# A change to a kernel

A Trainium2 kernel in raw Bass. Each change is traced through the code before it is run; then its result is given, and at the end why.

## The inputs

From the reference program:

~~~python
D_MODEL = 1024
BATCH = 1
SEQ = 256
DEPTH = 2
CHUNK = 64
Q_BLOCK = 128
N_A_LAYERS = DEPTH // 2
N_B_LAYERS = DEPTH - N_A_LAYERS
CONV_WIDTH = 31
D_FF = 4 * D_MODEL
N_HEADS = 8
QK_NOPE_DIM = 128
QK_ROPE_DIM = 64
QK_HEAD_DIM = QK_NOPE_DIM + QK_ROPE_DIM
V_HEAD_DIM = 128
Q_LORA_RANK = 384
KV_LORA_RANK = 256
ROPE_BASE = 10000.0
RMS_EPS = 1e-6
LN_EPS = 1e-5
HEAD_DIM = 64
ROPE_DIM = HEAD_DIM // 4
ROPE_THETA = 500000.0
N_FOX_HEADS = 8
N_DSA_HEADS = 8
N_MOBA_HEADS = D_MODEL // HEAD_DIM
DSA_KV_RANK = 128
DSA_NOPE_DIM = HEAD_DIM - ROPE_DIM
DSA_V_DIM = HEAD_DIM
N_IDX_HEADS = 4
IDX_DIM = 64
DSA_TOPK_MAX = 256
MOBA_BLOCK = 256
MOBA_TOPB_MAX = 3
D_FF_2 = 2816
CONV_WIDTH_2 = 3
MOBA_Q_CHUNK = 16
EPS = 1e-6
N_EVEN = (DEPTH + 1) // 2
N_ODD = DEPTH // 2
FOX_WIDTH = N_FOX_HEADS * HEAD_DIM
DSA_WIDTH = N_DSA_HEADS * HEAD_DIM
EVEN_IN_DIM = sum(EVEN_SIZES)
ODD_IN_DIM = 3 * N_MOBA_HEADS * HEAD_DIM
_drawn_inputs = setup_inputs
def setup_inputs(seed=0):
    out = dict(first_inputs(seed))
    for name, value in second_inputs(seed + 1).items():
        if name != "x":
            out[name + "_2"] = value
    return out
def setup_inputs(seed=0):
    import zlib
    import numpy as np
    out = dict(_drawn_inputs(seed))
    spreads = {}
    factors = {'conv_b_pw1': 2.865,
     'conv_ln_b': 2.749,
     'mla_q_norm_g': 3.315,
     'attn_norm_2': 8.0,
     'ffn_norm_2': 8.0,
     'final_norm_2': 2.91,
     'b_fox_f_2': 5.232,
     'g_ckv_2': 8.0,
     'w_uk_2': 2.951,
     'conv_b_2': 8.0}
    for name, (base, spread) in spreads.items():
        noise = np.random.default_rng([zlib.crc32(name.encode()), seed]).standard_normal(out[name].shape)
        drawn = base * np.exp(spread * noise) if base else spread * noise
        out[name] = __import__('jax').numpy.asarray(drawn.astype(out[name].dtype))
    for name, factor in factors.items():
        out[name] = (out[name] * factor).astype(out[name].dtype)
    return out
~~~

## The kernel

This version passes the check below. Parts that the changes do not touch are left out, as marked.

~~~python
from contextlib import ExitStack
import numpy as np
import concourse.bass as bass
from concourse import mybir
P = 128
D = 1024
T = 256
DC = D // P
TT = T // P
D_FF = 4096
FC = D_FF // P
# ... lines 12 to 17 stand in the diff
Q_RANK, KV_RANK = 384, 256
MOBA_HEADS = 16
HD = 64
ROPE2 = 16
IDX_HEADS = 4
TOPK = T // 4
CHUNK = 64
UNIT = 4096
HALF = UNIT // 2
SW = 256.0
SX = 4.0
SF = 1.0
INV = 1.0 / (SW * SX)
INVF = 1.0 / (SW * SF)
RMS_EPS = 1e-6
LN_EPS = 1e-5
MASKED = -1e30
TAKEN = -3e38
RING = 4
# ... lines 37 to 39 left out
SPAN = P + T
F32 = mybir.dt.float32
F16 = mybir.dt.float16
# ... lines 43 to 45 left out
STREAM = [("pw1", 4), ("pw2", 2), ("ff1_0", 8), ("ff2_0", 8), ("kv", 1), ("dq", 1), ("ukv", 1), ("uq", 2),
          ("wo", 2), ("ff1_1", 8), ("ff2_1", 8), ("even", 6), ("oute", 2), ("up_0", 11), ("down_0", 8),
          ("odd", 6), ("outo", 2), ("up_1", 11), ("down_1", 8)]
FIRST = {}
UNITS = 0
for _name, _n in STREAM:
    FIRST[_name] = UNITS
    UNITS += _n
HALVES = 2 * UNITS
USED = {2 * FIRST["kv"] + 1: 3 * D - HALF, 2 * FIRST["dq"] + 1: 3 * D - HALF, 2 * FIRST["uq"]: 5 * Q_RANK,
        2 * FIRST["uq"] + 1: 5 * Q_RANK, 2 * FIRST["uq"] + 2: 2 * Q_RANK, 2 * FIRST["uq"] + 3: 1,
        2 * FIRST["even"] + 2: D + DC * (HEADS + IDX_HEADS), 2 * FIRST["even"] + 3: 1}
QUARTER = HALF // 4
SPREAD = {"mla": (1, 2 * FIRST["uq"] + 5, 2), "even": (0, 2 * FIRST["even"] + 12, 4), "moba": (0, 2 * FIRST["odd"] + 13, 3)}
def spread(kind, step, last):
    first, g, halves = SPREAD[kind]
    n = step - first
# ... lines 63 to 70 stand in the diff
VCOLS = 0
# ... lines 72 to 78 stand in the diff
for _name, _n in CONSTANTS:
    CCOL[_name] = CCOLS
    CCOLS += _n
NORMS = [("mix_pre_0", DC), ("mix_post_0", DC), ("ffn_pre_0", DC), ("ffn_post_0", DC), ("mix_pre_1", DC),
         ("kv_norm", KV_RANK // P), ("q_norm", Q_RANK // P), ("mix_post_1", DC), ("ffn_pre_1", DC),
         ("ffn_post_1", DC), ("attn_0", DC), ("g_ckv", 1), ("ffn2_0", DC), ("attn_1", DC), ("ffn2_1", DC),
         ("final", DC)]
NORM_AT = {}
NORM_CHUNKS = dict(NORMS)
for _i, (_name, _n) in enumerate(NORMS):
    NORM_AT[_name] = _i
def _starts(names):
    at, found = 0, {}
    for name in names:
        found[name] = at
        at += NORM_CHUNKS.get(name, DC)
    return found
LATE = ("ffn_pre_0", "mix_pre_1", "ffn_pre_1", "attn_0", "ffn2_0", "attn_1", "ffn2_1")
LATE_ADDED = ("ffn2_0", "attn_1", "ffn2_1")
POSTS = ("mix_post_0", "ffn_post_0", "mix_post_1", "ffn_post_1")
SCALE_AT = _starts(["mix_pre_0", "kv_norm", "q_norm", "g_ckv"])
# ... lines 100 to 111 stand in the diff
    c = np.zeros((P, CCOLS), np.float32)
    def put(name, value):
# ... lines 114 to 119 stand in the diff
        m = np.where(allowed, 0.0, MASKED)
        return np.concatenate([m[:P, :P], m[P:, :]], axis=1)
    put("mla_mask", spans(k // CHUNK <= q // CHUNK))
    put("causal", spans(k <= q))
    d = np.arange(P)
# ... lines 125 to 134 left out
    ang = np.arange(T, dtype=np.float32)[None, :] * inv[d % half][:, None]
    put("cos", np.cos(ang))
    put("sin", np.sin(ang) * np.where(d % ROPE < half, -1.0, 1.0)[:, None])
    put("upto", np.concatenate([(np.arange(P)[:, None] + t * P <= k) for t in range(TT)], axis=1))
    pick = np.zeros((P, HEADS))
    pick[0:HEADS] = pick[32:32 + HEADS] = np.eye(HEADS) * HD ** 0.5
# ... lines 141 to 147 stand in the diff
    return c
def conformer_mla_fox_dsa_moba_kernel(nc, w_stream, vec_dram, const_dram, x_dram, pos_dram, out_dram):
    with ExitStack() as ctx:
        def sb(name, shape, dt=F32):
            return ctx.enter_context(nc.sbuf_tensor(name, shape, dt))
        def sem(name):
            return ctx.enter_context(nc.semaphore(name))
        staged = sb("staged", [P, 2, UNIT])
        w_hi = sb("w_hi", [P, 2, UNIT], F16)
        w_lo = sb("w_lo", [P, 2, UNIT], F16)
        vec = sb("vec", [P, VCOLS])
# ... lines 159 to 163 left out
        x_hi = sb("x_hi", [P, DC, T], F16)
        x_lo = sb("x_lo", [P, DC, T], F16)
        f_hi = sb("f_hi", [P, FC, T], F16)
        f_lo = sb("f_lo", [P, FC, T], F16)
        qT = sb("qT", [P, 12, T])
        kT = sb("kT", [P, 9, T])
        val = f_lo[:, FC // 2:, :].rearrange("p c t -> p (c t)").bitcast(F32).rearrange("p (t d) -> p t d", t=TT)
        stat = sb("stat", [P, 5, T])
        tmp = sb("tmp", [P, 4, T])
# ... lines 173 to 177 left out
        probs = sb("probs", [P, 3, SPAN])
        probsT = sb("probsT", [P, 2, SPAN])
        peak = sb("peak", [P, 2, 8])
        idx = sb("idx", [P, 2, SPAN])
# ... lines 182 to 187 left out
        decay_q = xn
        decay_k = sb("decay_k", [P, T])
        ckvt = sb("ckvt", [P, TT, P])
# ... lines 191 to 205 stand in the diff
            return vec[:, VCOL[name] + i:VCOL[name] + i + n]
        def k(name, n=None):
            n = n or dict(CONSTANTS)[name]
            return cst[:, CCOL[name]:CCOL[name] + n]
# ... lines 210 to 212 left out
        landed = [sem("landed_0"), sem("landed_1")]
        hi_split = sem("hi_split")
        lo_split = sem("lo_split")
        squared = sem("squared")
# ... lines 217 to 234 stand in the diff
        normed_rows = sem("normed_rows")
        x_hi_ready = sem("x_hi_ready")
        x_lo_ready = sem("x_lo_ready")
        act_step = sem("act_step")
        dve_step = sem("dve_step")
        h_ready = {n: sem(f"h_ready_{n}") for n in ("mix_0", "ffn_0", "mix_1", "ffn_1", "oute", "down_0",
                                                   "outo", "down_1")}
        product = {n: sem(f"{n}_product") for n, _ in STREAM}
        drained = {n: sem(f"{n}_drained") for n, _ in STREAM if n not in h_ready}
# ... lines 244 to 248 left out
        stored = sem("stored")
        glu = sem("glu")
        conv_ready = sem("conv_ready")
# ... lines 252 to 258 stand in the diff
        f_lo_ready = [sem(f"f_lo_ready_{i}") for i in range(2)]
        g_first = [sem(f"g_first_{i}") for i in range(2)]
        g_normed = [sem(f"g_normed_{i}") for i in range(2)]
# ... lines 262 to 310 left out
        KINDS = {
            "mla": dict(heads=HEADS, latent=HEADS, terms=mla_terms, mask=lambda hd: k("mla_mask"), pair=False,
                        scale=float(NOPE + ROPE) ** -0.5, v=lambda hd, t: val[:, t, P * hd:P * hd + P]),
# ... lines 314 to 316 left out
            "moba": dict(heads=MOBA_HEADS, latent=MOBA_HEADS, terms=moba_terms, mask=lambda hd: k("causal"), pair=True,
                         scale=HD ** -0.5, v=lambda hd, t: val[:, t, HD * hd:HD * hd + HD]),
# ... lines 319 to 344 left out
        def _(sp):
            sp.dma_start(h[:], x_dram).then_inc(x_loaded, 16)
            early = CCOL["mla_mask"]
            sp.dma_start(cst[:, 0:early], const_dram[:, 0:early]).then_inc(loaded, 16)
            sp.dma_start(vec[:], vec_dram).then_inc(loaded, 16)
            def load(u, s):
                sp.dma_start(staged[:, s:s + 1, :], w_stream[bass.ds(u, 1)].rearrange("u p n -> p u n")).then_inc(
                    landed[s], 16)
            for e in range(2):
                half = slice(HALF * e, HALF * e + HALF)
                sp.dma_start(staged[:, 0, half], w_stream[0, :, half]).then_inc((landed_early, landed[0])[e], 16)
            load(1, 1)
            sp.dma_start(cst[:, early:], const_dram[:, early:]).then_inc(late_loaded, 16)
            sp.dma_start(posi[:], pos_dram).then_inc(late_loaded, 16)
            def stream(first, end, columns):
                def unit(i, u):
                    sp.wait_ge(lo_split, i * 4 + (2 * u - 2))
                    sp.dma_start(staged[:, u % 2:u % 2 + 1, 0:columns],
                                 w_stream[bass.ds(i * 2 + u, 1), :, 0:columns].rearrange("u p n -> p u n")).then_inc(
                        landed[u % 2], 16)
                with sp.Fori(0, (end - first) // 2) as i:
                    unit(i, first)
# ... lines 367 to 373 stand in the diff
                at = down + dict(STREAM)[f"down_{layer}"]
                stream(down, at, D_FF2)
            for c in range(DC):
                sp.wait_ge(out_written, c + 1)
                sp.dma_start(out_dram[:, c, :], xn[:, c, :]).then_inc(stored, 16)
            sp.wait_ge(stored, 16 * DC)
        @block.tensor
        def _(pe):
            def weights(s, o, n):
                return w_hi[:, s, o:o + n], w_lo[:, s, o:o + n]
            def features(out, s, o, kc, xh, xl, fresh=None):
                for c in range(kc):
                    if fresh:
                        fresh(c)
                    wh, wl = weights(s, o + P * c, P)
                    pe.matmul(out, wh, xh[:, c, :], start=(c == 0), stop=False)
                    pe.matmul(out, wh, xl[:, c, :], start=False, stop=False)
                    last = pe.matmul(out, wl, xh[:, c, :], start=False, stop=(c == kc - 1))
                return last
            def part(name, s, first, end, kc, xh, xl, c):
# ... lines 394 to 418 left out
            def arrived(g):
                pe.wait_ge(lo_split, g + 1)
# ... lines 421 to 467 left out
            def linear(name, per_unit, xh, xl, fresh=None, done=0):
                u0 = FIRST[name]
                n = 0
                for u in range(u0, u0 + dict(STREAM)[name]):
                    for j in range(per_unit):
                        if n >= done:
                            if j in (0, (per_unit + 1) // 2) or n == done:
                                arrived(2 * u + (j >= (per_unit + 1) // 2))
                            features(ps[:, bank(name, n), 0:T], u % 2, j * DC * P, DC, xh, xl,
                                     fresh if n == 0 else None).then_inc(product[name], 1)
                        n += 1
# ... lines 479 to 485 left out
            def attention(kind, start=0, stop=None, behind=None):
# ... lines 487 to 490 left out
                for i in range(start, length(kind) + BEHIND_LAG[kind] if behind else stop or length(kind)):
# ... lines 492 to 514 left out
                    if 0 <= hd < H:
# ... lines 516 to 531 left out
                        pe.matmul(o[:, P:T], spec["v"](hd, 1), pT[:, T:SPAN], start=False, stop=True).then_inc(s["out"], 1)
                    hd = i - OUT_LAG - UP_LAG
                    if latent <= hd < H:
# ... lines 535 to 539 left out
                        pe.matmul(ps[r:r + 64, c % 2, 0:T], v("w_uv2", HD * (hd - latent), HD), tmp[:, hd % 2, :], start=True,
                                  stop=True).then_inc(o_up, 1)
            pe.wait_ge(dve_step, 2)
            keep_warm(7)
            pe.wait_ge(loaded, 32)
# ... lines 545 to 578 stand in the diff
            last.then_inc(ln_summed, 1)
            keep_warm(9)
            together("pw2", 3, x_hi, x_lo, normed("layer_norm"))
            linear("pw2", 4, x_hi, x_lo, done=3)
            sums("mix_post_0")
            keep_warm(9)
            def mlp(layer):
                one, two = f"ff1_{layer}", f"ff2_{layer}"
                u0 = FIRST[one]
                def hidden_chunk(i, n):
                    s, j = n // 4, n % 4
                    if j % 2 == 0:
                        pe.wait_ge(lo_split, i * 4 + (2 * (u0 + s) + j // 2 + 1))
                    wait_from(pe, drained[one], i * 8 + (n + 1 - RING))
                    features(ps[:, n % RING, 0:T], (u0 + s) % 2, j * DC * P, DC, x_hi, x_lo).then_inc(product[one], 1)
# ... lines 594 to 600 left out
                pe.wait_ge(drained[one], FC - RING + 2)
# ... lines 602 to 766 left out
            def glu_mlp(layer):
                up, down = f"up_{layer}", f"down_{layer}"
                u0, units = FIRST[up], dict(STREAM)[up]
                def unit(i, s):
                    for j in range(2):
# ... lines 772 to 774 left out
                        first = isinstance(i, int) and i == 0 and n == 0
# ... lines 776 to 832 left out
        def _(act):
# ... lines 834 to 843 left out
            def quarter(g, q):
                o = HALF * (g % 2) + QUARTER * q
                act.wait_ge(landed[g // 2 % 2], 16 * (g // 4 + 1))
                ins = act.activation(w_hi[:, g // 2 % 2, o:o + QUARTER], staged[:, g // 2 % 2, o:o + QUARTER], ACT.Copy,
                                     scale=SW)
# ... lines 849 to 854 left out
            def root(name):
                late = name in LATE
                act.wait_ge(summed, NORM_AT[name] + 1)
                act.activation(stat[:, 0, :], STAT, ACT.Sqrt, bias=k("input_eps" if late else "rms_eps"),
                               scale=(INV ** -2 if late else 1.0) / (P * NORM_CHUNKS[name])).then_inc(rooted, 1)
            def begin(name, dst, ready, i, c, ahead=0):
                act.wait_ge(ready, i * 2 + (c + 1 + ahead))
                at = bass.ds(i * 2 + c, 1)
                act.activation(dst[:, at, :], h[:, at, :], ACT.Copy,
                               scale=vec[:, bass.ds(i * 2 + (VCOL["kv_in" if name == "mix_pre_1" else name] + c), 1)]
# ... lines 865 to 890 left out
            def attention(kind, start=0, stop=None):
                spec, s = KINDS[kind], A[kind]
                H, latent = spec["heads"], spec["latent"]
                for i in range(start, stop or length(kind)):
# ... lines 895 to 905 left out
                    if 0 <= hd < H:
# ... lines 907 to 909 left out
                        act.activation(probsT[:, hd % 2, :], ps[:, (6, 2)[hd % 2], 0:SPAN], ACT.Copy).then_inc(
                            s["probsT"], 1)
                    hd = i - OUT_LAG - 1
                    if latent <= hd < H:
# ... lines 914 to 916 left out
                        act.activation(tmp[:, hd % 2, :], ps[:, (7, 3)[hd % 2], 0:T], ACT.Copy).then_inc(o_lat, 1)
                    for c, b, hd in ended(kind, i):
# ... lines 919 to 922 left out
                        act.activation(x_hi[:, c, :], ps[:, b, 0:T], ACT.Copy, scale=SX).then_inc(s["o_hi"], 1)
# ... lines 924 to 928 left out
            for g in range(2):
                split(g)
            his("mix_pre_0", x_hi)
# ... lines 932 to 983 stand in the diff
            act.wait_ge(ln_summed, 2)
            act.activation(stat[:, 2, :], STAT, ACT.Sqrt, bias=k("ln_eps"), scale=1.0 / D).then_inc(ln_rooted, 1)
            for c in range(DC + 1):
                if c < DC:
                    act.wait_ge(ln_scaled, c + 1)
                    act.activation(xn[:, c, :], xn[:, c, :], ACT.Silu, bias=v("ln_b", c), scale=v("ln_g", c)).then_inc(
                        act_step, 1)
                if c:
                    act.wait_ge(act_step, c)
                    act.activation(x_hi[:, c - 1, :], xn[:, c - 1, :], ACT.Copy, scale=SX).then_inc(x_hi_ready, 1)
# ... lines 994 to 996 left out
            def mlp(layer):
# ... lines 998 to 1002 left out
                def hidden_chunk(i, n):
                    r = tmp[:, n % 2:n % 2 + 1, :]
                    if n % 2 == 1:
                        act.wait_ge(product[one], i * 8 + (n + 1))
# ... lines 1007 to 1011 left out
                    act.activation(f_hi[:, bass.ds(i * 8 + n, 1), :], r, ACT.Square, scale=SF ** 0.5).then_inc(
# ... lines 1013 to 1018 left out
                if layer == 0:
                    act.wait_ge(tables, 1)
                    act.activation(tmp[:, 2, :], tmp[:, 0, :], ACT.Sin).then_inc(sines, 1)
                    act.activation(tmp[:, 3, :], tmp[:, 0, :], ACT.Sin, scale=0.5).then_inc(sines, 1)
                u0, units = FIRST[two], dict(STREAM)[two]
                def unit(i, s):
                    act.wait_ge(product[two], i * 2 + (s + 1))
# ... lines 1026 to 1030 left out
                    unit(i, 1)
                unit(units // 2 - 1, 0)
                root(f"ffn_post_{layer}")
            def last_halves(name, e):
# ... lines 1035 to 1041 stand in the diff
                begin("mix_pre_1", f_hi, h_ready["ffn_0"], 0, c)
            last_halves("ff2_0", 1)
            root("mix_pre_1")
            u0 = FIRST["kv"]
            act.wait_ge(product["kv"], 2)
            split(2 * u0 + 4)
            squares("kv_norm", kT, lambda c: act.wait_ge(drained["kv"], c + 1))
            act.wait_ge(product["kv"], 3)
            split(2 * u0 + 5)
            u0 = FIRST["dq"]
            def square_latent(n):
                act.wait_ge(drained["dq"], n + 1)
                act.activation(sq[:, n, :], qT[:, n, :], ACT.Square).then_inc(squared, 1)
# ... lines 1055 to 1059 left out
            act.wait_ge(product["dq"], 3)
# ... lines 1061 to 1094 left out
            def weighted(i):
# ... lines 1096 to 1098 left out
                act.activation(scores[:, i % 2, :], ps[:, 4 + i % 2, 0:SPAN], ACT.Relu,
                               scale=float(HD) ** -0.5 * float(IDX_HEADS) ** -0.5).then_inc(dots_relu, 1)
# ... lines 1101 to 1142 left out
            def glu_mlp(layer, last_stage):
# ... lines 1144 to 1149 left out
                def pair(i, n, parts=(True, True)):
# ... lines 1151 to 1156 left out
                    if old:
                        act.wait_ge(u_drained[layer], i * 4 + n)
                        act.activation(f_hi[:, bass.ds(i * 4 + (n - 1), 1), :], tmp[:, 3 - j:4 - j, :], ACT.Copy,
                                       scale=SF).then_inc(p_hi_ready[layer], 1)
# ... lines 1161 to 1163 left out
                    if new:
                        act.wait_ge(drained[up], i * 4 + (n + 1))
                        wait_from(act, u_drained[layer], i * 4 + (n - 1))
                        act.activation(tmp[:, j, :], pad[:, j, 0:T], ACT.Identity,
                                       bias=vec[:, bass.ds(i * 4 + (VCOL[f"b_cv_{layer}"] + n), 1)],
                                       scale=vec[:, bass.ds(i * 4 + (VCOL[f"taps2_{layer}"] + n), 1)]).then_inc(
# ... lines 1170 to 1213 left out
            behind("outo", "ffn2_1")
            glu_mlp(1, True)
            root("final")
# ... lines 1217 to 1234 stand in the diff
                    pool.wait_ge(squared, at + c + 1)
                    if c > 1:
                        pool.wait_ge(pool_added, base + c - 1)
                    pool.tensor_tensor(stat[:, 4, :], sq[:, 0, :] if c == 1 else stat[:, 4, :], sq[:, c, :],
                                       ALU.add).then_inc(pool_added, 1)
            def scale_gates(layer):
                pool.wait_ge(inverted, NORM_AT[f"ffn2_{layer}"] + 1)
                with pool.Fori(0, GC // 2) as i:
                    for j in range(2):
                        pool.wait_ge(g_silu[layer], i * 2 + (j + 1))
                        pool.tensor_tensor(tmp[:, j, :], tmp[:, j, :], LATE_SCALE, ALU.mult).then_inc(g_normed[layer], 1)
# ... lines 1246 to 1254 left out
            def add_to_h(name, ready):
                for c in range(DC):
                    pool.wait_ge(m_scaled, DC * POSTS.index(name) + c + 1)
# ... lines 1258 to 1281 left out
        def _(dve):
            steps = [0]
            def step(ins):
                steps[0] += 1
                ins.then_inc(dve_step, 1)
                return steps[0]
            def chain(ins):
                dve.wait_ge(dve_step, step(ins))
# ... lines 1290 to 1312 left out
            def scale(name, src, gain, dst):
# ... lines 1314 to 1345 left out
                        dve.tensor_scalar(m[:, n, :], ps[:, n % RING, 0:T], INV, v("b_pw2", n), ALU.mult,
                                          ALU.add).then_inc(drained[name], 1)
# ... lines 1348 to 1376 left out
            def quarter(g, q):
# ... lines 1378 to 1380 left out
                ins = dve.scalar_tensor_tensor(w_lo[at], staged[at], SW, w_hi[at], ALU.mult, ALU.subtract)
# ... lines 1382 to 1412 left out
            def angles():
# ... lines 1414 to 1426 left out
                dve.tensor_scalar(tmp[:, 0, :], sq[:, 1, :], 3.1415925, -3.1415925, ALU.min, ALU.max).then_inc(tables, 1)
                dve.wait_ge(sines, 2)
                step(dve.tensor_scalar(sin2[:], tmp[:, 2, :], k("sign2"), None, ALU.mult))
                chain(dve.tensor_tensor(cos2[:], tmp[:, 3, :], tmp[:, 3, :], ALU.mult))
                chain(dve.tensor_scalar(cos2[:], cos2[:], -2.0, 1.0, ALU.mult, ALU.add))
            dve.memset(pad[:], 0.0)
# ... lines 1433 to 1502 stand in the diff
                    dve.tensor_tensor(conv[:, c, :], conv[:, c, :], stat[:, 1, :], ALU.mult).then_inc(ln_scaled, 1)
                if c >= 3:
# ... lines 1505 to 1511 stand in the diff
                u0 = FIRST[one]
                split(2 * u0 + 2)
                invert(f"ffn_pre_{layer}")
                dve.wait_ge(inverted, NORM_AT[f"ffn_pre_{layer}"] + 1)
                def hidden_low(i, n):
# ... lines 1517 to 1519 left out
                    dve.scalar_tensor_tensor(f_lo[:, at, :], f, SF, f_hi[:, at, :], ALU.mult, ALU.subtract).then_inc(
                        f_lo_ready[layer], 1)
                def hidden_chunk(i, n):
                    dve.wait_ge(product[one], i * 8 + (n + 1))
# ... lines 1524 to 1607 left out
            bias = v("b_fox", 0, HEADS)
# ... lines 1609 to 1678 left out
            def glu_mlp(layer):
# ... lines 1680 to 1685 left out
                def pair(i, n, parts=(True, True)):
# ... lines 1687 to 1698 left out
                    if new:
                        taps = [vec[:, bass.ds(i * 4 + (VCOL[f"taps2_{layer}"] + GC * q + n), 1)] for q in range(TAPS2)]
# ... lines 1701 to 1770 left out
def stream_of(a):
    out = np.zeros((UNITS, P, UNIT), np.float32)
    def put(name, unit, at, blocks):
        for b in blocks:
            out[FIRST[name] + unit, :, at:at + b.shape[1]] = b
            at += b.shape[1]
    def fill(name, chunks, per_unit, first=0):
# ... lines 1778 to 1783 left out
    first, gate = woven(a["conv_w_pw1"][0])
# ... lines 1785 to 1824 left out
def vectors_of(a):
    out = np.zeros((P, VCOLS), np.float32)
    def put(name, value):
        x = np.asarray(value, np.float32).reshape(-1, P).T
        out[:, VCOL[name]:VCOL[name] + x.shape[1]] = x
    for layer in range(2):
        for name in ("mix_pre", "mix_post", "ffn_pre", "ffn_post"):
            put(f"{name}_{layer}", a[f"{name}_g"][layer])
        put(f"attn_{layer}", a["attn_norm_2"][layer])
# ... lines 1834 to 1845 stand in the diff
    out[:, VCOL["w_uv2"]:VCOL["w_uv2"] + HEADS * HD] = a["w_uv_2"][0].reshape(P, HEADS * HD)
    return out
def kernel(**inputs):
# ... lines 1849 to 1859 left out
    args = [nc.dram_tensor(n, x.shape, mybir.dt.from_np(x.dtype), kind="ExternalInput").ap() for n, x in arrays.items()]
    args.append(nc.dram_tensor("out", (P, DC, T), F32, kind="ExternalOutput").ap())
# ... lines 1862 to 1864 left out
~~~

## The check

Each version is built for the chip and then run in the instruction-level simulator with its race detector on. The run must end, and the outputs must be finite and agree with the reference within bounds. A version can fail by a data race, a semaphore race, a deadlock, NaN or inf, wrong values, a read of memory that it has not written, or a refusal by the build. The simulator fills memory that was never written with NaN and refuses most reads of bytes that still belong to an earlier tile.

## Change 1, to the kernel above

~~~diff
--- before.py
+++ after.py
@@ -12,6 +12,13 @@
 D_FF2 = 2816
 GC = D_FF2 // P
 TAPS = 31
+PACK = 4
+PACKS = 8
+CPART = P // PACK
+U_LEN = T + PACK * (PACKS - 1)
+U_PAD = T + 32
+U_RING = 4
+SHIFTED = 16 * PACK * PACK
 TAPS2 = 3
 HEADS = 8
 NOPE, ROPE = 128, 64
@@ -63,8 +70,8 @@
     return [(g + q // 4, q % 4) for q in range(max(n, 0), 4 * halves if last else min(n + 1, 4 * halves))]
 SCALED_GAINS = ("ffn_pre_0", "mix_pre_1", "kv_in", "ffn_pre_1", "attn_0", "ffn2_0", "attn_1", "ffn2_1")
 VECTORS = [*((_name, DC) for _name in SCALED_GAINS), ("mix_pre_0", DC), ("mix_post_0", DC), ("mix_post_1", DC),
-           ("ffn_post_0", DC), ("ffn_post_1", DC), ("b_pw1", 2 * DC), ("taps", TAPS * DC),
-           ("b_dw", DC), ("ln_g", DC), ("ln_b", DC), ("b_pw2", DC), ("q_norm", Q_RANK // P), ("kv_norm", KV_RANK // P),
+           ("ffn_post_0", DC), ("ffn_post_1", DC), ("b_dw", DC), ("b_pw1", 2 * DC), ("taps", PACKS * PACK * DC),
+           ("ln_g", DC), ("ln_b", DC), ("b_pw2", DC), ("q_norm", Q_RANK // P), ("kv_norm", KV_RANK // P),
            ("final", DC), ("g_ckv", 1), ("taps2_0", TAPS2 * GC), ("taps2_1", TAPS2 * GC), ("b_cv_0", GC),
            ("b_cv_1", GC), ("b_fox", HEADS), ("w_uk2", 4 * P), ("w_uv2", HEADS * HD)]
 VCOL = {}
@@ -72,7 +79,7 @@
 for _name, _n in VECTORS:
     VCOL[_name] = VCOLS
     VCOLS += _n
-CONSTANTS = [("ident", P), ("ones", P), ("rms_eps", 1), ("input_eps", 1), ("ln_eps", 1), ("mla_mask", SPAN),
+CONSTANTS = [("copies", CPART * PACK), ("ones", P), ("rms_eps", 1), ("input_eps", 1), ("ln_eps", 1), ("mla_mask", SPAN), ("ident", P),
              ("causal", SPAN), ("swap", P), ("swap2", P), ("cos", T), ("sin", T), ("upto", TT * T), ("pick", HEADS), ("freq2", 1), ("sign2", 1)]
 CCOL = {}
 CCOLS = 0
@@ -100,12 +107,6 @@
 SQUARE_AT = _starts(["mix_pre_0", "ffn_pre_0", "mix_pre_1", "kv_norm", "q_norm", "ffn_pre_1", "attn_0", "g_ckv", "ffn2_0",
                      "attn_1", "ffn2_1"])
 ADDED_AT = _starts(["mix_post_0", "ffn_post_0", "mix_post_1", "ffn_post_1", "final"])
-CONV_VECTOR = (0, 2, 4)
-CONV_POOL = (1, 6)
-CONV_TENSOR = (3, 5, 7)
-SHARED = {CONV_TENSOR[-1]: 9, CONV_POOL[-1]: 5}
-TENSOR_TAPS = TAPS * len(CONV_TENSOR) - SHARED[CONV_TENSOR[-1]]
-POOL_TAPS = (TAPS - 1) * len(CONV_POOL) - SHARED[CONV_POOL[-1]]
 SPLIT_AT = _starts(["mix_pre_0", "layer_norm", "ffn_pre_0", "mix_pre_1", "kv_norm", "q_norm", "ffn_pre_1", "attn_0",
                     "ffn2_0", "attn_1", "ffn2_1"])
 def constants():
@@ -114,6 +115,8 @@
         value = np.asarray(value, np.float32)
         c[:value.shape[0], CCOL[name]:CCOL[name] + value.shape[1]] = value
     put("ident", np.eye(P))
+    part = np.arange(P) % CPART
+    put("copies", np.repeat(part[:, None] == np.arange(CPART)[None, :], PACK, axis=1))
     put("ones", np.ones((P, P)))
     q, k = np.arange(T)[:, None], np.arange(T)[None, :]
     def spans(allowed):
@@ -141,7 +144,7 @@
     put("pick", pick)
     put("rms_eps", np.full((P, 1), RMS_EPS))
     put("input_eps", np.full((P, 1), RMS_EPS / INV ** 2))
-    put("ln_eps", np.full((P, 1), LN_EPS))
+    put("ln_eps", np.full((P, 1), LN_EPS / INV ** 2))
     freq = np.float32(500000.0) ** (-np.arange(0, ROPE2, 2, dtype=np.float32) / np.float32(ROPE2))
     put("freq2", np.where(turned, freq[d % half2], 0.0)[:, None])
     put("sign2", np.where(turned, np.where(d % HD < half2, -1.0, 1.0), 0.0)[:, None])
@@ -191,15 +194,18 @@
         late_col = sb("late_col", [P, TT])
         LATE_SCALE = stat[:, 2, :]
         g_in = (f_hi[:, FC - DC:FC], f_lo[:, FC - DC:FC])
-        u_pad = f_hi[:].rearrange("p c t -> p (c t)").bitcast(F32)[:, 0:DC * (TAPS - 1 + T)].rearrange(
-            "p (c t) -> p c t", c=DC)
         conv = xn
-        diags = [f_lo[:].rearrange("p c t -> p (c t)").bitcast(F32), qT[:].rearrange("p c t -> p (c t)")]
-        DIAGS = (FC * T // 2 + 12 * T) // P
-        def diagonal(n):
-            n %= DIAGS
-            first = FC * T // 2 // P
-            return diags[0][:, P * n:P * n + P] if n < first else diags[1][:, P * (n - first):P * (n - first) + P]
+        def pack_weights(b):
+            return b[:].rearrange("p c t -> p (c t)").rearrange("p (c q m r) -> p c q m r", c=DC, q=PACKS, r=PACK)
+        pack_hi, pack_lo = pack_weights(f_hi), pack_weights(f_lo)
+        glu_parts = probs[:].rearrange("p b n -> p (b n)").bitcast(F16).rearrange("p (b h t) -> p b h t", b=U_RING, h=2)
+        U_SIZE = PACK * 2 * U_LEN
+        shifted = [b[:].rearrange("p c t -> p (c t)").bitcast(F16)[:, U_SIZE * i:U_SIZE * (i + 1)].rearrange(
+            "p (r h t) -> p r h t", r=PACK, h=2) for b in (qT, kT) for i in range(2)]
+        idx16 = idx[:].rearrange("p b n -> p (b n)").bitcast(F16)
+        TAP_COLS = PACKS * PACK * DC
+        taps_hi, taps_lo, copies16 = (idx16[:, 0:TAP_COLS], idx16[:, TAP_COLS:2 * TAP_COLS],
+                                      idx16[:, 2 * TAP_COLS:2 * TAP_COLS + CPART * PACK])
         ps = ctx.enter_context(nc.psum_tensor("ps", [P, 8, 512], F32))
         STAT = ps[:, 7, 0:T]
         def v(name, i=0, n=1):
@@ -217,18 +223,17 @@
         m_squared = sem("m_squared")
         m_added = sem("m_added")
         x_loaded = sem("x_loaded")
+        tables_made = sem("tables_made")
+        pack_built = sem("pack_built")
+        u_hi_ready = sem("u_hi_ready")
+        u_lo_ready = sem("u_lo_ready")
+        u_shifted = [sem(f"u_shifted_{b}") for b in range(U_RING)]
         conv_product = sem("conv_product")
-        conv_added = sem("conv_added")
-        conv_started = sem("conv_started")
-        pool_diag = sem("pool_diag")
-        act_diag = sem("act_diag")
-        diag_used = sem("diag_used")
-        conv_drained = sem("conv_drained")
+        conv_half = sem("conv_half")
         summed = sem("summed")
         inverted = sem("inverted")
         rooted = sem("rooted")
         scaled = sem("scaled")
-        gains_scaled = sem("gains_scaled")
         pool_added = sem("pool_added")
         col_turned = sem("col_turned")
         col_ready = sem("col_ready")
@@ -252,7 +257,6 @@
         ln_summed = sem("ln_summed")
         ln_centred = sem("ln_centred")
         ln_squared = sem("ln_squared")
-        ln_inverted = sem("ln_inverted")
         ln_rooted = sem("ln_rooted")
         ln_scaled = sem("ln_scaled")
         f_hi_ready = [sem(f"f_hi_ready_{i}") for i in range(2)]
@@ -367,7 +371,21 @@
                     unit(i, first + 1)
                 if (end - first) % 2:
                     unit(0, end - 1)
-            at = 2
+            def spread_glu(c):
+                sp.wait_ge(u_lo_ready, c + 1)
+                if c >= U_RING:
+                    sp.wait_ge(conv_product, c - U_RING + 1)
+                for j in range(PACK):
+                    for r in range(PACK):
+                        sp.dma_start(shifted[c % U_RING][CPART * j:CPART * j + CPART, r, :, :],
+                                     glu_parts[CPART * r:CPART * r + CPART, c % U_RING, :, j:j + U_LEN]).then_inc(u_shifted[c % U_RING], 16)
+            for u in range(2, 8):
+                sp.wait_ge(lo_split, 2 * u - 2)
+                sp.dma_start(staged[:, u % 2, :], w_stream[u]).then_inc(landed[u % 2], 16)
+                if 3 <= u < 7:
+                    spread_glu(2 * u - 6)
+                    spread_glu(2 * u - 5)
+            at = 8
             for layer in range(2):
                 down = FIRST[f"down_{layer}"]
                 stream(at, down, UNIT)
@@ -545,34 +563,45 @@
             sums("mix_pre_0")
             keep_warm(8)
             together("pw1", 2, x_hi, x_lo, normed("mix_pre_0"))
-            linear("pw1", 4, x_hi, x_lo, done=2)
-            def mean(chunks, ends=False):
-                for n, c in enumerate(chunks):
-                    if c in CONV_VECTOR:
-                        pe.wait_ge(conv_ready, CONV_VECTOR.index(c) + 1)
-                    elif c in SHARED:
-                        pe.wait_ge(conv_ready, len(CONV_VECTOR) + 1 + list(SHARED).index(c))
-                    elif c in CONV_POOL:
-                        pe.wait_ge(conv_added, (CONV_POOL.index(c) + 1) * (TAPS - 1))
-                    else:
-                        pe.wait_ge(conv_drained, CONV_TENSOR.index(c) + 1)
-                    last = pe.matmul(STAT, k("ones"), conv[:, c, :], start=(c == 1), stop=(ends and n == len(chunks) - 1))
-                if ends:
+            def glu_chunk(j):
+                u, s = FIRST["pw1"] + j // 2, (FIRST["pw1"] + j // 2) % 2
+                for e in range(2):
+                    n = 2 * j + e
+                    if e == 0:
+                        arrived(2 * u + j % 2)
+                    if j >= 2:
+                        pe.wait_ge((drained["pw1"], glu)[e], j - 1)
+                    features(ps[:, n % RING, 0:T], s, n % 4 * DC * P, DC, x_hi, x_lo).then_inc(product["pw1"], 1)
+            def conv_chunk(c):
+                b = 4 + c % 3
+                pe.wait_ge(u_shifted[c % U_RING], SHIFTED * (c // U_RING + 1))
+                pe.wait_ge(pack_built, 2 * c + 2)
+                if c >= 3:
+                    pe.wait_ge(conv_ready, c - 2)
+                u = shifted[c % U_RING]
+                for q in range(PACKS):
+                    for r in range(PACK):
+                        o = ps[CPART * r:CPART * r + CPART, b, :].rearrange("p (h t) -> p h t", h=2)
+                        pe.matmul(o, pack_hi[:, c, q, :, r], u[:, r, :, PACK * q:PACK * q + T], start=(q == 0), stop=False)
+                    for r in range(PACK):
+                        last = pe.matmul(ps[CPART * r:CPART * r + CPART, b, 0:T], pack_lo[:, c, q, :, r],
+                                         u[:, r, 0, PACK * q:PACK * q + T], start=False, stop=(q == PACKS - 1))
+                last.then_inc(conv_product, 1)
+            def mean(c):
+                pe.wait_ge(conv_ready, c + 1)
+                last = pe.matmul(STAT, k("ones"), conv[:, c, :], start=(c == 0), stop=(c == DC - 1))
+                if c == DC - 1:
                     last.then_inc(ln_summed, 1)
-            for q, c in enumerate(CONV_TENSOR):
-                pe.wait_ge(glu, c + 1)
-                count = min(TAPS, TENSOR_TAPS - TAPS * q)
-                for tap in range(count):
-                    n = TAPS * q + tap
-                    if n < DIAGS:
-                        pe.wait_ge(pool_diag, n + 1)
-                    else:
-                        pe.wait_ge(act_diag, n - DIAGS + 1)
-                    pe.matmul(ps[:, 4 + q, 0:T], diagonal(n), u_pad[:, c, tap:tap + T], start=(tap == 0),
-                              stop=(tap == count - 1)).then_inc(diag_used, 1)
-                if q == 1:
-                    mean((1, 3, 0, 2))
-            mean((5, 4, 7, 6), True)
+            for j in range(1, DC):
+                glu_chunk(j)
+                if j >= 2:
+                    conv_chunk(j - 2)
+            conv_chunk(DC - 2)
+            for c in range(DC - 2):
+                mean(c)
+            conv_chunk(DC - 1)
+            mean(DC - 2)
+            mean(DC - 1)
             for c in range(DC):
                 pe.wait_ge(ln_squared, c + 1)
                 last = pe.matmul(STAT, k("ones"), sq[:, c, :], start=(c == 0), stop=(c == DC - 1))
@@ -932,52 +961,28 @@
             for g in range(2, 4):
                 split(g)
             act.wait_ge(loaded, 32)
-            todo = [(c, tap) for c in CONV_POOL for tap in range(TAPS - SHARED.get(c, 0))]
-            def taps(count, chunks):
-                for _ in range(count):
-                    if not todo or todo[0][0] >= chunks:
-                        return
-                    c, tap = todo.pop(0)
-                    if tap == 0:
-                        act.wait_ge(glu, c + 1)
-                        act.activation(conv[:, c, :], u_pad[:, c, 0:T], ACT.Identity, bias=v("b_dw", c),
-                                       scale=v("taps", c)).then_inc(conv_started, 1)
-                        continue
-                    n = CONV_POOL.index(c) * (TAPS - 1) + tap - 1
-                    if n >= 4:
-                        act.wait_ge(conv_added, n - 3)
-                    act.activation(tmp[:, n % 4, :], u_pad[:, c, tap:tap + T], ACT.Copy,
-                                   scale=v("taps", DC * tap + c)).then_inc(conv_product, 1)
+            def conv_second(c):
+                act.wait_ge(conv_product, c + 1)
+                act.activation(conv[:, c, :], ps[:, 4 + c % 3, T:2 * T], ACT.Identity, bias=v("b_dw", c)).then_inc(
+                    conv_half, 1)
             u0 = FIRST["pw1"]
+            act.wait_ge(tables_made, 1)
             for j in range(DC):
                 act.wait_ge(product["pw1"], 2 * j + 1)
                 if j >= 2:
                     act.wait_ge(glu, j - 1)
                 act.activation(m[:, 2 * (j % 2), :], ps[:, 2 * j % RING, 0:T], ACT.Sigmoid, bias=v("b_pw1", DC + j),
                                scale=INV).then_inc(drained["pw1"], 1)
-                act.wait_ge(product["pw1"], 2 * j + 2)
-                act.activation(m[:, 2 * (j % 2) + 1, :], ps[:, (2 * j + 1) % RING, 0:T], ACT.Identity,
-                               bias=v("b_pw1", j), scale=INV).then_inc(drained["pw1"], 1)
                 split(2 * u0 + j + 4)
-                if j:
-                    taps(4, j)
-            made = DIAGS
-            for q, c in enumerate(CONV_TENSOR):
-                while made < min(TAPS * (q + 2) + DIAGS // 2, TENSOR_TAPS):
-                    act.wait_ge(diag_used, made - DIAGS + 1)
-                    act.activation(diagonal(made), k("ident"), ACT.Copy,
-                                   scale=v("taps", DC * (made % TAPS) + CONV_TENSOR[made // TAPS])).then_inc(act_diag, 1)
-                    made += 1
-                    if made % 2:
-                        taps(1, DC)
-                if q == len(CONV_TENSOR) - 1:
-                    taps(TAPS * len(CONV_POOL), DC)
-                    break
-                if q:
-                    taps(6, DC)
-                act.wait_ge(diag_used, TAPS * (q + 1))
-                act.activation(conv[:, c, :], ps[:, 4 + q, 0:T], ACT.Identity, bias=v("b_dw", c)).then_inc(
-                    conv_drained, 1)
+                act.wait_ge(glu, j + 1)
+                if j >= U_RING:
+                    act.wait_ge(u_shifted[j - U_RING], SHIFTED)
+                act.activation(glu_parts[:, j % U_RING, 0, TAPS - 1:TAPS - 1 + T], m[:, 2 * (j % 2) + 1, :], ACT.Copy,
+                               scale=INV * SX).then_inc(u_hi_ready, 1)
+                if j >= 3:
+                    conv_second(j - 3)
+            for c in range(DC - 3, DC):
+                conv_second(c)
             for c in range(DC):
                 act.wait_ge(ln_centred, c + 1)
                 act.activation(sq[:, c, :], conv[:, c, :], ACT.Square).then_inc(ln_squared, 1)
@@ -1035,7 +1040,6 @@
                 u = FIRST[name] + dict(STREAM)[name] - 1
                 act.wait_ge(product[name], dict(STREAM)[name])
                 split(2 * u + e + 4)
-            act.wait_ge(gains_scaled, 1)
             mlp(0)
             last_halves("ff2_0", 0)
             for c in range(DC):
@@ -1217,18 +1221,13 @@
         @block.gpsimd
         def _(pool):
             pool.wait_ge(loaded, 32)
-            for n in range(DIAGS):
-                pool.tensor_scalar(diagonal(n), k("ident"), v("taps", DC * (n % TAPS) + CONV_TENSOR[n // TAPS]), None,
-                                   ALU.mult).then_inc(pool_diag, 1)
-            n = 0
-            for q, c in enumerate(CONV_POOL):
-                pool.wait_ge(conv_started, q + 1)
-                for tap in range(1, TAPS - SHARED.get(c, 0)):
-                    pool.wait_ge(conv_product, n + 1)
-                    if tap > 1:
-                        pool.wait_ge(conv_added, n)
-                    pool.tensor_tensor(conv[:, c, :], conv[:, c, :], tmp[:, n % 4, :], ALU.add).then_inc(conv_added, 1)
-                    n += 1
+            pool.wait_ge(tables_made, 4)
+            for c in range(DC):
+                for taps, packed in ((taps_hi, pack_hi), (taps_lo, pack_lo)):
+                    w = taps[:, PACKS * PACK * c:PACKS * PACK * (c + 1)].rearrange("p (q r) -> p q r", q=PACKS)
+                    pool.tensor_tensor(packed[:, c, :, :, :], w.unsqueeze(2).to_broadcast([P, PACKS, CPART, PACK]),
+                                       copies16.rearrange("p (m r) -> p m r", r=PACK).unsqueeze(1).to_broadcast(
+                                           [P, PACKS, CPART, PACK]), ALU.mult).then_inc(pack_built, 1)
             def add_squares(name):
                 base, at = (DC - 1) * LATE_ADDED.index(name), SQUARE_AT[name]
                 for c in range(1, DC):
@@ -1433,70 +1432,47 @@
             dve.memset(logf_rows[:], 0.0)
             chain(dve.memset(decay_k[:], 0.0))
             step(dve.memset(decay_k[32:DECAY, :], 1.0))
-            step(dve.memset(u_pad, 0.0))
+            step(dve.memset(probs[:], 0.0))
             dve.wait_ge(loaded, 32)
             at = slice(VCOL[SCALED_GAINS[0]], VCOL[SCALED_GAINS[-1]] + DC)
-            dve.tensor_scalar(vec[:, at], vec[:, at], SX, None, ALU.mult).then_inc(gains_scaled, 1)
+            dve.tensor_scalar(vec[:, at], vec[:, at], SX, None, ALU.mult)
+            at = slice(VCOL["b_dw"], VCOL["b_pw1"] + DC)
+            dve.tensor_scalar(vec[:, at], vec[:, at], 1.0 / INV, None, ALU.mult).then_inc(tables_made, 1)
+            dve.tensor_copy(copies16, k("copies")).then_inc(tables_made, 1)
+            dve.tensor_scalar(taps_hi, v("taps", 0, TAP_COLS), SW, None, ALU.mult).then_inc(tables_made, 1)
+            dve.wait_ge(tables_made, 3)
+            dve.scalar_tensor_tensor(taps_lo, v("taps", 0, TAP_COLS), SW, taps_hi, ALU.mult, ALU.subtract).then_inc(tables_made, 1)
             invert("mix_pre_0")
             split(0)
             scale("mix_pre_0", h, "mix_pre_0", (x_hi, x_lo))
             for g in range(1, 4):
                 split(g)
-            share = m[:, 4, :]
-            lanes, waiting, behind_tap = [], [*CONV_VECTOR, *SHARED], {}
-            def taps(count, chunks):
-                for _ in range(count):
-                    while len(lanes) < 2 and waiting and waiting[0] < chunks:
-                        c = waiting.pop(0)
-                        lanes.append([c, TAPS - SHARED[c] if c in SHARED else 0])
-                    if not lanes:
-                        return
-                    c, tap = lanes[0]
-                    at = share if c == CONV_POOL[-1] else conv[:, c, :]
-                    if c not in behind_tap:
-                        dve.wait_ge(glu, c + 1)
-                        taken = u_pad[:, c, tap:tap + T]
-                        behind_tap[c] = step(
-                            dve.tensor_scalar(at, taken, v("taps", DC * tap + c), None, ALU.mult) if at is share else
-                            dve.tensor_scalar(at, taken, v("taps", DC * tap + c), v("b_dw", c), ALU.mult, ALU.add))
-                    else:
-                        dve.wait_ge(dve_step, behind_tap[c])
-                        ins = dve.scalar_tensor_tensor(at, u_pad[:, c, tap:tap + T], v("taps", DC * tap + c), at, ALU.mult,
-                                                       ALU.add)
-                        if tap < TAPS - 1 or c not in CONV_VECTOR:
-                            behind_tap[c] = step(ins)
-                        else:
-                            ins.then_inc(conv_ready, 1)
-                    lanes[0][1] += 1
-                    if tap == TAPS - 1:
-                        lanes.pop(0)
-                    else:
-                        lanes.append(lanes.pop(0))
+            def conv_first(c):
+                dve.wait_ge(conv_half, c + 1)
+                dve.tensor_tensor(conv[:, c, :], conv[:, c, :], ps[:, 4 + c % 3, 0:T], ALU.add).then_inc(conv_ready, 1)
             u0 = FIRST["pw1"]
+            dve.wait_ge(tables_made, 1)
             for j in range(DC):
-                dve.wait_ge(drained["pw1"], 2 * j + 2)
-                dve.tensor_tensor(u_pad[:, j, TAPS - 1:TAPS - 1 + T], m[:, 2 * (j % 2), :], m[:, 2 * (j % 2) + 1, :],
-                                  ALU.mult).then_inc(glu, 1)
+                dve.wait_ge(drained["pw1"], j + 1)
+                dve.wait_ge(product["pw1"], 2 * j + 2)
+                dve.scalar_tensor_tensor(m[:, 2 * (j % 2) + 1, :], ps[:, (2 * j + 1) % RING, 0:T], v("b_pw1", j),
+                                         m[:, 2 * (j % 2), :], ALU.add, ALU.mult).then_inc(glu, 1)
                 split(2 * u0 + j + 4)
-                if j:
-                    taps(7, j)
-            taps(TAPS * DC, DC)
-            dve.wait_ge(dve_step, max(behind_tap.values()))
-            dve.wait_ge(diag_used, TENSOR_TAPS)
-            c = CONV_TENSOR[-1]
-            dve.tensor_tensor(conv[:, c, :], conv[:, c, :], ps[:, 4 + len(CONV_TENSOR) - 1, 0:T], ALU.add).then_inc(
-                conv_ready, 1)
-            dve.wait_ge(conv_added, POOL_TAPS)
-            c = CONV_POOL[-1]
-            dve.tensor_tensor(conv[:, c, :], conv[:, c, :], share, ALU.add).then_inc(conv_ready, 1)
+                dve.wait_ge(u_hi_ready, j + 1)
+                dve.scalar_tensor_tensor(glu_parts[:, j % U_RING, 1, TAPS - 1:TAPS - 1 + T], m[:, 2 * (j % 2) + 1, :],
+                                         INV * SX, glu_parts[:, j % U_RING, 0, TAPS - 1:TAPS - 1 + T], ALU.mult,
+                                         ALU.subtract).then_inc(u_lo_ready, 1)
+                if j >= 3:
+                    conv_first(j - 3)
+            for c in range(DC - 3, DC):
+                conv_first(c)
             dve.wait_ge(ln_summed, 1)
-            dve.wait_ge(conv_ready, len(CONV_VECTOR) + len(SHARED))
+            dve.wait_ge(conv_ready, DC)
             chain(dve.tensor_scalar(stat[:, 0, :], STAT, 1.0 / D, None, ALU.mult))
             for c in range(DC):
                 dve.tensor_tensor(conv[:, c, :], conv[:, c, :], stat[:, 0, :], ALU.subtract).then_inc(ln_centred, 1)
             dve.wait_ge(ln_rooted, 1)
-            dve.reciprocal(stat[:, 1, :], stat[:, 2, :]).then_inc(ln_inverted, 1)
-            dve.wait_ge(ln_inverted, 1)
+            chain(dve.reciprocal(stat[:, 1, :], stat[:, 2, :]))
             dve.wait_ge(ln_centred, DC)
             for c in range(DC + 3):
                 if c < DC:
@@ -1505,7 +1481,7 @@
                     x_lows("layer_norm", c - 3, (x_hi, x_lo))
             into_m("pw2", "mix_post_0")
             invert("mix_post_0")
-            dve.wait_ge(gains_scaled, 1)
+            dve.wait_ge(tables_made, 1)
             post("mix_post_0", "ffn_pre_0", (x_hi, x_lo))
             def mlp(layer):
                 one, two = f"ff1_{layer}", f"ff2_{layer}"
@@ -1834,12 +1810,16 @@
         put(f"ffn2_{layer}", a["ffn_norm_2"][layer])
         put(f"taps2_{layer}", a["conv_w_2"][layer])
         put(f"b_cv_{layer}", a["conv_b_2"][layer])
-    for name, value in (("b_pw1", a["conv_b_pw1"]), ("taps", a["conv_w_dw"]), ("b_dw", a["conv_b_dw"]),
+    for name, value in (("b_pw1", a["conv_b_pw1"]), ("b_dw", a["conv_b_dw"]),
                         ("ln_g", a["conv_ln_g"]), ("ln_b", a["conv_ln_b"]), ("b_pw2", a["conv_b_pw2"]),
                         ("q_norm", a["mla_q_norm_g"]), ("kv_in", a["kv_in_g"]), ("kv_norm", a["kv_norm_g"]),
                         ("final", a["final_norm_2"]), ("g_ckv", a["g_ckv_2"])):
         put(name, value)
     out[:, VCOL["b_fox"]:VCOL["b_fox"] + HEADS] = a["b_fox_f_2"][0]
+    w = np.zeros((PACKS * PACK, D), np.float32)
+    w[:TAPS] = a["conv_w_dw"][0]
+    w = w.reshape(PACKS, PACK, DC, PACK, CPART).transpose(1, 4, 2, 0, 3)
+    out[:, VCOL["taps"]:VCOL["taps"] + PACKS * PACK * DC] = w.reshape(P, PACKS * PACK * DC)
     uk = np.zeros((HEADS, HD, P), np.float32)
     uk[:, ROPE2:, :] = a["w_uk_2"][0].transpose(1, 2, 0)
     out[:, VCOL["w_uk2"]:VCOL["w_uk2"] + 4 * P] = uk.reshape(4, P, P).transpose(1, 0, 2).reshape(P, 4 * P)
~~~

### Trace

1. The hunks in order.
 - Constants PACK=4, PACKS=8, CPART=32, U_LEN=284, U_PAD, U_RING=4, SHIFTED=256.
 - VECTORS: "b_dw" moves before "b_pw1", taps becomes 256 columns (248 before). CONSTANTS: "copies" (128 columns) comes first, "ident" goes after "mla_mask". The CONV_* tables go. ln_eps is divided by INV².
 - Buffers: `u_pad`, `diags` go. `pack_hi`/`pack_lo` lie over f_hi/f_lo, `glu_parts` over probs, `shifted` over qT/kT, fp16 taps over idx.
 - Semaphores: tables_made, pack_built, u_hi_ready, u_lo_ready, u_shifted[4] and conv_half are new; conv_added, gains_scaled, ln_inverted and others go.
 - SP: units 2..7 unrolled, with spread_glu. PE: glu_chunk, conv_chunk, mean. ACT: conv_second. Pool: packed weights. DVE: tables, GLU, conv_first. Host: taps layout.

2. Sizes. SPAN = 384. probs: 3·384 fp32 = 2304 fp16; glu_parts wants (b=4, h=2, t), so t = 288 = U_PAD. Reads j:j+284 with j≤3 end at 287. Writes 30:286. The rest is zero from `dve.memset(probs[:], 0.0)`. shifted: U_SIZE = 4·2·284 = 2272 fp16. qT: 12·256·2 = 6144; two need 4544. kT: 9·256·2 = 4608 ≥ 4544. idx: 2·384·2 = 1536 fp16; taps 256+256+128 = 640. pack: FC·T = 8192 fp16 = 8·8·m·4, so m = 32. All fit.

3. Arithmetic of the convolution. Output channel chunk c, partition 32r+m. `shifted[...][32j+m, r, h, t]` = glu_parts[32r+m, h, j+t]. For pack q the moving operand at t=4q.. gives u[channel 32r+m, 4q+j+t], tap 4q+j. The weight pack_hi[32j+m, c, q, m', r] = taps[32j+m, c, q, r]·copies[32j+m, m', r], and copies is nonzero for p%32 == m'. Host: w reshaped (q, j, c, r, m) and transposed (1,4,2,0,3) gives (j, m, c, q, r), column c·32+q·4+r. This matches. Tap 31 is zero; maximal index 28+256 = 284. Good.

4. Scaling. m holds (ps + b_pw1/INV)·sigmoid, that is u/INV. The hi copy has scale INV·SX, giving u·SX. Product with taps·SW gives conv/INV. b_dw/INV is added. LayerNorm then works on conv/INV with eps/INV². The sigmoid uses `v("b_pw1", DC + j)` unscaled with scale=INV. The scaled slice is b_dw start to b_pw1+DC: b_dw and the first DC columns of b_pw1, adjacent in VECTORS. This agrees. fp16 range: u·4 and taps·256 are ordinary, h1·h2 go to fp32. The ps halves: T:2T holds hi·lo of u, since `(h t)` with h=1 is u_lo. conv_second takes T:2T plus bias, conv_first adds 0:T. Complete.

5. tables_made. Four increments: b_dw scale, copies, taps_hi, then a wait of 3, then taps_lo. All come from DVE in one in-order queue. ACT waits ≥1: the first increment is the vec scaling, since DVE is strict FIFO and completes in order. Pool waits for 4. Is `gains_scaled` replaced? Its instruction has no increment now, but precedes the one that increments first on the same engine. ACT's mlp(0) drops `act.wait_ge(gains_scaled, 1)`; ACT waited tables_made≥1 earlier. Does completion of the second imply the first? The VectorE queue is strict FIFO and these write disjoint or adjacent ranges. Could the two slices overlap? The first ends at VCOL["ffn2_1"→"attn_1"...]: SCALED_GAINS[-1] = "attn_1"? The tuple ends "ffn2_0","attn_1","ffn2_1", before mix_pre_0. No overlap with b_dw.

6. DVE's own read of scaled b_pw1 is behind `dve.wait_ge(tables_made, 1)`. Pool read of taps_hi, copies16 follows wait 4. Does any tables_made wait allow different increments? All come from one engine in order, so no.

7. u_shifted[b]: 16 DMAs of 16 = 256 = SHIFTED. Two rounds per buffer: c and c+4. The PE waits 256 then 512. Could round 2 increments meet a wait for 256? Round 2 is issued after `conv_product ≥ c-3`, and that conv chunk waited for 256, so round 1 is complete. ACT's `wait_ge(u_shifted[j - U_RING], SHIFTED)` for j=4..7 is a wait for 256, possibly after round 2 starts? Round 2 for c=j needs u_lo_ready ≥ j+1, which follows ACT's hi write for j. Ordered.

8. glu_parts reuse: ACT waits u_shifted before overwriting hi of slot j%4; DVE's lo write waits u_hi_ready ≥ j+1, after ACT. Ordered. shifted reuse: conv_product ≥ c-3 covers chunk c-4. Good. Zero borders: probs memset is a `step` on DVE; the ACT hi write at columns 30:286 of probs is ordered through tables_made (DVE, later) and glu. SP reads the border after u_lo_ready. Good.

9. m slots. DVE writes m[2(j%2)+1] at j; the earlier reader at j-2 is the ACT hi copy: DVE waited u_hi_ready ≥ j-1. Its own lo read at j-2 is earlier on DVE than the GLU write at j-1, and ACT waited `glu` ≥ j before the `u_hi_ready` increment to j that DVE awaits at j-1. ACT writes m[2(j%2)] after glu ≥ j-1. The DVE split lo read waits glu indirectly: `dve.wait_ge(u_hi_ready, j+1)`, ACT waited glu j+1. Good.

10. PSUM product ring. n = 2j, 2j+1 in banks 0..3. PE waits for j≥2: drained["pw1"] ≥ j-1 for 2j (reader of 2(j-2)); glu ≥ j-1 for 2j+1. Good. `together("pw1", 2, ...)` makes n=0,1. RING reuse before: sum in bank 7. conv banks 4,5,6: reuse c≥3 waits conv_ready ≥ c-2, i.e. chunk c-3 added; conv_second came before. Bank 4 sharing ACT read of T:2T and DVE read of 0:T: DVE waits conv_half ≥ c+1, so they are serial. Bank 6 used earlier by keep_warm: same PE engine, order kept. drained["pw1"] now totals 8, not 16; other waits on it in unseen lines, `together`, need not exist as n=0,1 come first.

11. Matmul flags. For q=0, four starts write quadrants r=0..3 of bank b, whole 512 columns. Each clears only its own quadrant. The lo product accumulates at 0:T. The stop flag: T:2T never gets stop=True by the q=7 hi matmul, `stop=False`; the last matmul with stop=True writes 0:T only. The chip gives last_mm no effect. Operand legality: N = 512 fp32 = one bank; the moving operand is `u[:, r, :, 4q:4q+256]`, 3-D. Output partitions 32r with M=32. Stationary `[:, c, q, :, r]` has step 4, 32 columns. K=128 rows, one row tile only, so no row-tile collision.

12. Deadlock check. PE order: glu 1; glu 2, conv 0; glu 3, conv 1; … glu 7, conv 5; conv 6; means 0..5; conv 7. conv 0 needs u_shifted[0]≥256: SP issues spread_glu(0) in u=3, after `lo_split ≥ 4`, that is units 0 and 1 split. Order on SP: u=2 waits lo_split ≥2; u=3 waits ≥4, loads, spread 0, 1; u=4 waits lo_split ≥ 6, loads, spread 2, 3; u=5 waits ≥8, spread 4,5; u=6 ≥10, spread 6,7; u=7 ≥12. lo_split: g=0..3 before the loop, then split(2u0+j+4)=j+4 at j, with u0=0.
 - split(4) at DVE j=0 needs unit 2 landed: lo_split≥2. Fine. Unit 2 overwrites slot 0 in w_hi; split(4) overwrites half 0 used by product n=0,1 (waited product ≥2). split(5) needs product ≥4. Fine.
 - spread(0) needs u_lo_ready 1, fine. Spread(1) needs DVE j=1, whose split(5) uses unit 2. Good. Spread(1) precedes u=4's wait.
 - u=4 waits lo_split ≥6: j=1 done. Splits j=2,3 use unit 3 (halves 6,7), loaded. Spread 2,3 need DVE j=2,3. DVE j=3's split(7) uses unit 3. Then u=5 waits ≥8. DVE j=4: split(8) uses unit 4, loaded. DVE end of j=3: conv_first(0) needs conv_half 1, ACT conv_second(0) at j=3 needs conv_product 1: conv 0 after glu_chunk(2). Good.
 - spread 4 in u=5: conv_product≥1; u_lo 5 needs DVE j=4, needs product 10 = glu_chunk(4), after conv 1, which needs u_shifted[1], issued at u=3. Good. glu_chunk(5) is after conv 2, needs spread 2. Spread 5 needs j=5: split(9), unit 4. conv_first(1) at j=4: conv 1. Good.
 - u=6 loads unit 6, waits lo_split≥10. ok. Spread 6: u_lo 7; j=6 split(10) is unit 5. Good. Spread 7: split(11), unit 5; conv_product≥4: conv 3, after glu 5. Good. glu 7 comes after conv 4, needing spread 4. Good.

13. ACT versus pack_built: Pool waits tables_made 4, writes f_hi/f_lo, ends with 16; conv c waits 2c+2. The weights sit in f_hi/f_lo until mlp(0) writes them, long after all conv products through summed chains. val, in f_lo's upper half, comes later. idx, probs, qT, kT have later writers (attention among them), after ff layers. Pool's reads of idx taps end before pack_built 16, which conv 7 waits for.

14. Was the early constant cut changed? SP loads `cst[:, 0:CCOL["mla_mask"]]` early: copies, ones, eps. "ident" now arrives with late_loaded. Early readers of ident before: Pool and ACT diagonals, removed; keep_warm is partly unseen and starts after dve_step 2, before loaded, so it reads no constant. Later ident readers (transposes) come after waits on late_loaded, in lines left out. The causal mask sits in the same late group, read by attention.

15. dve_step: `pe.wait_ge(dve_step, 2)` early. `chain` waits for exact numbers. The chained reciprocal replaced ln_inverted; the STAT wait `conv_ready, DC` matches 8 increments. STAT: mean needs conv_ready c+1; ln_squared sums use bank 7 with start after DVE's read: ln_squared follows ln_centred, which follows stat[0]. Does the chain count stay valid for ACT act_step? act_step unchanged.

16. ISA legality. DMA source `glu_parts[32r:32r+32, b, :, j:j+284]`, 3-D with partition in dim 0; dtype F16 both sides; 2-byte alignment at odd j allowed. shifted destination the same. Pool `tensor_tensor` with 4-D [128, 8, 32, 4]: w unsqueezed step 0, copies step 0; partition plus three free dims. fp16 inputs fine, all SBUF. `b_dw` bias fp32. DVE `scalar_tensor_tensor` with PSUM in0, per-partition scalar and SBUF in1: one PSUM input.

17. Host: shape `conv_w_dw[0]` into `w[:TAPS]` assumes [31, 1024]; before, `put("taps", conv_w_dw)` flattened to DC·tap + c, consistent. glu_parts fp16 range: the bias factor 2.865 on b_pw1 still leaves small values. Dropped lo·lo terms cost about 2⁻²².

18. Removed waits: PE no longer waits on `normed("mix_pre_0")` in linear for n≥2, but together passed it for all chunks. ACT `conv[:, c]` is xn: earlier xn users (mix_pre scaling) precede product pw1. ACT hi write into x_hi waits ln: act writes x_hi after all pw1 products. Pool's first writes to f_hi/f_lo: `his("mix_pre_0", x_hi)` uses x_hi, no f buffer. Squares for mix_pre_0 go to sq. qT, kT have no earlier user printed.

19. Weighing. The riskiest access is the second-round overwrite of `shifted[b]` by SP while PE reads; `sp.wait_ge(conv_product, c - U_RING + 1)` closes it. The next is the first vec scaling without its own increment, ordered by DVE's FIFO before tables_made 1. Left open are the late ident waits and the simulator's view of an unsignalled DVE write. No fault stands in the printed lines, so a pass is the forecast.

Verdict before the run: it passes the check (chance of passing: 75 in 100).

### Result

The version failed with a data race.

~~~text
RaceCondition: Single-core race (core 0)
WRITE(w_hi) without proper synchronization with prior op READ(w_hi) which is PE instruction #70, but this WRITE is only synchronized with PE instructions through #68.
Prior Instruction I-445 :  PE Matmult out=[dt.float32@ps_set+512:[[4096, 128], [1, 256]]] in=[dt.float16@x_lo_set+1792:[[2048, 128], [1, 256]], dt.float16@w_hi_set+1920:[[8192, 128], [1, 128]]] start_tensor_calc=False stop_tensor_calc=False tile_size=(128, 128) tile_position=(0, 0) 
Current Instruction I-7223 : ACT Activation wait:S[landed_0]>=32 out=[dt.float16@w_hi_set:[[8192, 128], [1, 2048]]] in=[dt.float32@staged_set:[[8192, 128], [1, 2048]], 0, 256, 0] func=ActivationFunctionType.Copy  update:S[hi_split]++1
~~~

## Trying a fix

The message says that an ACT activation writes `w_hi` columns 0 to 2047 of slot 0 (waiting `landed_0` for 32, so it is `split(4)`, at j=0) while PE instruction #70 still reads column 1920. The writer is synchronised only through PE #68. Column 1920 is block 7 of product n=1, since n=1 starts at 1024. The half serves n=2j and 2j+1, but ACT now waits only for `product["pw1"]` at 2j+1. The change removed ACT's wait for 2j+2 along with the Identity activation, and DVE's own wait does not hold ACT. A repair must order ACT's split behind product 2j+2. Putting that wait directly before the split leaves the sigmoid free to start earlier, and mends every j; DVE already has its wait.

~~~diff
--- before.py
+++ after.py
@@ -974,4 +974,5 @@
                 act.activation(m[:, 2 * (j % 2), :], ps[:, 2 * j % RING, 0:T], ACT.Sigmoid, bias=v("b_pw1", DC + j),
                                scale=INV).then_inc(drained["pw1"], 1)
+                act.wait_ge(product["pw1"], 2 * j + 2)
                 split(2 * u0 + j + 4)
                 act.wait_ge(glu, j + 1)
~~~

With product 2j+2 awaited, both chunks that read the half are finished before ACT overwrites it. No cycle arises: `glu_chunk(j)` needs only the GLU of chunk j-2, and `conv_chunk(j-3)` before it needs spreads and halves from earlier rounds of ACT and DVE. No count changes. The remaining risk is a second fault that the early stop hid, in the packed weights, the late `ident` constants or the unsignalled `vec` scaling; none shows in the printed lines. Chance of passing: 80 in 100.

The patched version passed the check.

The pass confirms that ACT's missing wait was the race, and the check found no second fault behind it; the patched version was not run on a chip. It cures the fault. Moving the split below `act.wait_ge(glu, j + 1)` should serve too, untested. "needs only the GLU of chunk j-2" is false: `glu_chunk(j)` also waits for `drained["pw1"]` and, through `arrived`, for `lo_split`.

## Why change 1 failed

A buffer may be overwritten only after its last reader, and the writing engine itself must be ordered behind that reader. The Trainium skill's architecture page supports this: engines run independently, and unsynchronised access to the same memory is a hazard. Before the change, ACT's own wait ahead of its Identity activation stood before the split. A chip would be exposed too: by the message's instruction numbers two `w_hi` reads at j = 0 (the body of `together` is left out), and up to 16 from j = 1.

The trace in hindsight. Step 12 went wrong: "split(4) overwrites half 0 used by product n=0,1 (waited product ≥2). split(5) needs product ≥4. Fine." That wait is DVE's, `dve.wait_ge(product["pw1"], 2 * j + 2)`. Two engines split: DVE writes `w_lo`, ACT writes `w_hi`. The trace identified the correct requirement and credited one engine's wait to both.

In the failing version, ACT's `glu` ≥ j+1 wait stands after the split, so it gives no cover, and the `glu` ≥ j-1 wait before it reaches back only to product 2j-2. Step 18 lists removed waits but omits the minus line `act.wait_ge(product["pw1"], 2 * j + 2)`. The PE wait that it lists as removed was never there: the old `linear("pw1", 4, x_hi, x_lo, done=2)` passed no `fresh`.

Step 19's "No fault stands in the printed lines" is therefore false.

To carry over. When a removed compute instruction takes its wait along, check which later reads and writes relied on the wait, first of all on that same engine. For weights split by two engines, prove separately for each writer that the readers of the bytes it overwrites are finished.
